# Overlapping the start of the MLP down projection with the end of the up projection: early loads of the first w2 blocks, per-bank PSUM release, and earlier operand splits

A Trainium2 kernel in raw Bass, reviewed for correctness before it was run.

## The reference

~~~python
import jax, jax.numpy as jnp
from jax import lax
import numpy as np
D_MODEL = 1024
BATCH = 1
SEQ = 1024
DEPTH = 2
N_MIXERS = 2
N_LAYERS_A = (DEPTH + 1) // 2
N_LAYERS_B = DEPTH // 2
D_FF = 4 * D_MODEL
EPS = 1e-6
CHUNK = 128
A_WIDTH = 2 * D_MODEL
A_GROUPS = 8
A_GROUP_DIM = A_WIDTH // A_GROUPS
B_HEADS = 16
B_HEAD_DIM = D_MODEL // B_HEADS
Q_BLOCK = 128
kernel_name = "hybrid_gmlp_stickbreaking_trunk"
def rms_norm(x, g):
    xf = x.astype(jnp.float32)
    y = xf * lax.rsqrt(jnp.mean(xf * xf, axis=-1, keepdims=True) + EPS)
    return (y * g.astype(jnp.float32)).astype(x.dtype)
def layer_norm(x, g, b):
    xf = x.astype(jnp.float32)
    mu = jnp.mean(xf, axis=-1, keepdims=True)
    xc = xf - mu
    y = xc * lax.rsqrt(jnp.mean(xc * xc, axis=-1, keepdims=True) + EPS)
    return (y * g.astype(jnp.float32) + b.astype(jnp.float32)).astype(x.dtype)
def chunked_gmlp(x, w_in, v_g, v_b, w_s, b_s, w_out):
    bn, s, _ = x.shape
    z = jax.nn.gelu(x @ w_in, approximate=False)
    u, v = jnp.split(z, 2, axis=-1)
    v = layer_norm(v, v_g, v_b)
    nc = s // CHUNK
    v = v.reshape(bn, nc, CHUNK, A_GROUPS, A_GROUP_DIM)
    causal = jnp.tril(jnp.ones((CHUNK, CHUNK), dtype=bool))
    w_causal = jnp.where(causal[None], w_s, jnp.zeros_like(w_s)).astype(v.dtype)
    mixed = jnp.einsum('gts,bcsgd->bctgd', w_causal, v)
    mixed = mixed + b_s.T.astype(v.dtype)[None, None, :, :, None]
    gated = u * mixed.reshape(bn, s, A_WIDTH)
    return gated @ w_out
def stick_breaking_attention(x, w_qkv, w_out):
    bn, s, _ = x.shape
    qkv = (x @ w_qkv).reshape(bn, s, 3, B_HEADS, B_HEAD_DIM)
    q, k, v = qkv[:, :, 0], qkv[:, :, 1], qkv[:, :, 2]
    scale = B_HEAD_DIM ** -0.5
    outs = []
    for blk in range(s // Q_BLOCK):
        q0 = blk * Q_BLOCK
        kv_len = q0 + Q_BLOCK
        qb = q[:, q0:kv_len]
        kb = k[:, :kv_len]
        vb = v[:, :kv_len]
        z = jnp.einsum('bthd,bshd->bhts', qb, kb).astype(jnp.float32) * scale
        t_pos = q0 + jnp.arange(Q_BLOCK)[:, None]
        s_pos = jnp.arange(kv_len)[None, :]
        causal = s_pos < t_pos
        log_keep = jnp.where(causal, jax.nn.log_sigmoid(-z), 0.0)
        survive = lax.cumsum(log_keep, axis=log_keep.ndim - 1, reverse=True) - log_keep
        log_a = jax.nn.log_sigmoid(z) + survive
        a = jnp.where(causal, jnp.exp(log_a), 0.0)
        outs.append(jnp.einsum('bhts,bshd->bthd', a.astype(vb.dtype), vb))
    o = jnp.concatenate(outs, axis=1).reshape(bn, s, D_MODEL)
    return o @ w_out
def squared_relu_mlp(x, w1, w2):
    return jnp.square(jax.nn.relu(x @ w1)) @ w2
def setup_inputs(seed: int = 0) -> dict:
    key = jax.random.key(seed)
    ks = jax.random.split(key, 16)
    f32 = jnp.float32
    def nrm(k, shape, scale):
        return jax.random.normal(k, shape, f32) * scale
    x = jax.random.normal(ks[0], (BATCH, SEQ, D_MODEL), f32)
    norm_mix_pre = 1.0 + nrm(ks[1], (DEPTH, D_MODEL), 0.02)
    norm_mix_post = 1.0 + nrm(ks[2], (DEPTH, D_MODEL), 0.02)
    norm_ffn_pre = 1.0 + nrm(ks[3], (DEPTH, D_MODEL), 0.02)
    norm_ffn_post = 1.0 + nrm(ks[4], (DEPTH, D_MODEL), 0.02)
    a_w_in = nrm(ks[5], (N_LAYERS_A, D_MODEL, 2 * A_WIDTH), D_MODEL ** -0.5)
    a_v_g = 1.0 + nrm(ks[6], (N_LAYERS_A, A_WIDTH), 0.02)
    a_v_b = nrm(ks[7], (N_LAYERS_A, A_WIDTH), 0.02)
    a_w_s = nrm(ks[8], (N_LAYERS_A, A_GROUPS, CHUNK, CHUNK), CHUNK ** -0.5)
    a_b_s = 1.0 + nrm(ks[9], (N_LAYERS_A, A_GROUPS, CHUNK), 0.01)
    a_w_out = nrm(ks[10], (N_LAYERS_A, A_WIDTH, D_MODEL), A_WIDTH ** -0.5)
    b_w_qkv = nrm(ks[11], (N_LAYERS_B, D_MODEL, 3 * D_MODEL), D_MODEL ** -0.5)
    b_w_out = nrm(ks[12], (N_LAYERS_B, D_MODEL, D_MODEL), D_MODEL ** -0.5)
    mlp_w1 = nrm(ks[13], (DEPTH, D_MODEL, D_FF), D_MODEL ** -0.5)
    mlp_w2 = nrm(ks[14], (DEPTH, D_FF, D_MODEL), D_FF ** -0.5)
    return {"x": x, "norm_mix_pre": norm_mix_pre, "norm_mix_post": norm_mix_post,
            "norm_ffn_pre": norm_ffn_pre, "norm_ffn_post": norm_ffn_post,
            "a_w_in": a_w_in, "a_v_g": a_v_g, "a_v_b": a_v_b, "a_w_s": a_w_s,
            "a_b_s": a_b_s, "a_w_out": a_w_out, "b_w_qkv": b_w_qkv, "b_w_out": b_w_out,
            "mlp_w1": mlp_w1, "mlp_w2": mlp_w2}
def reference(x, norm_mix_pre, norm_mix_post, norm_ffn_pre, norm_ffn_post,
              a_w_in, a_v_g, a_v_b, a_w_s, a_b_s, a_w_out,
              b_w_qkv, b_w_out, mlp_w1, mlp_w2):
    for i in range(DEPTH):
        h = rms_norm(x, norm_mix_pre[i])
        j = i // N_MIXERS
        if i % N_MIXERS == 0:
            m = chunked_gmlp(h, a_w_in[j], a_v_g[j], a_v_b[j], a_w_s[j], a_b_s[j], a_w_out[j])
        else:
            m = stick_breaking_attention(h, b_w_qkv[j], b_w_out[j])
        x = x + rms_norm(m, norm_mix_post[i])
        h = rms_norm(x, norm_ffn_pre[i])
        f = squared_relu_mlp(h, mlp_w1[i], mlp_w2[i])
        x = x + rms_norm(f, norm_ffn_post[i])
    return x
_drawn_inputs = setup_inputs
def setup_inputs(seed=0):
    import zlib
    import numpy as np
    out = dict(_drawn_inputs(seed))
    spreads = {}
    factors = {'norm_mix_post': 2.898,
     'norm_ffn_pre': 3.342,
     'norm_ffn_post': 10.38,
     'a_v_g': 33.901,
     'a_v_b': 33.476,
     'a_b_s': 49.698}
    for name, (base, spread) in spreads.items():
        noise = np.random.default_rng([zlib.crc32(name.encode()), seed]).standard_normal(out[name].shape)
        drawn = base * np.exp(spread * noise) if base else spread * noise
        out[name] = __import__('jax').numpy.asarray(drawn.astype(out[name].dtype))
    for name, factor in factors.items():
        out[name] = (out[name] * factor).astype(out[name].dtype)
    return out
~~~

## The kernel before

This version passed the check below.

Parts that the change does not touch are left out, as marked.

~~~python
from contextlib import ExitStack
import concourse.bass as bass
import concourse.mybir as mybir
from concourse.alu_op_type import AluOpType as ALU
F32, F32R, BF16 = mybir.dt.float32, mybir.dt.float32r, mybir.dt.bfloat16
ACT = mybir.ActivationFunctionType
P = 128
D = 1024
TOK = 1024
NT = TOK // P
KT = D // P
FF = 4 * D
AW = 2 * D
GROUPS = 8
UC = 256
US = KT * UC
HALF = 512
HEADS, HD = 16, 64
EPS = 1e-6
SCALE = HD ** -0.5
MASKED = -1.0e30
PASSES = ((0, 0), (0, 1), (1, 0))
CH_A, CH_M = AW // UC, FF // UC
U_V = 0
U_A = U_V + AW // UC
U_V2 = U_A + 2 * CH_A
U_QK = U_V2 + D // UC
U_O = U_QK + 2 * D // UC
U_END = U_O + D // UC
FI_V = 0
FI_A = FI_V + NT * AW // UC
FI_V2 = FI_A + 4 * CH_A
FI_QK = FI_V2 + NT * D // UC
FI_O = FI_QK + 4 * 2 * D // UC
FI_END = FI_O + NT * D // UC
HB = 2 * NT
BI_SET = 0
BI_A = BI_SET + 4
BI_END = BI_A + 4 * CH_A + 16 * (CH_A - 1)
TAIL = BI_A + 20 * (CH_A - 2) + 8
AI_A = 0
# ... lines 42 to 49 left out
UP = up_order()
UP_N = len(UP)
UP_AT = places(UP)
LEAVE = [x for x in UP[:8] if x != (1, 2)] + [(1, 2)] + UP[8:]
COPY_AT = places([x for x in UP if x[1] in (1, 5, 6)])
SUM_AT = places([x for x in LEAVE if x[1] in (3, 2, 7)])
OUT_AT = places([x for x in LEAVE if x[1] in (3, 2, 7, 4)])
COPY_N, SUM_N, OUT_N = len(COPY_AT), len(SUM_AT), len(OUT_AT)
ASUM_AT = places([(c, s) for c, p in UP if p in (4, 7) for s in ((4,) if p == 4 else (3, 1, 2))])
ASUM_N = len(ASUM_AT)
UP_BANK = {0: dict(A=0, B=1, C=5, D=4), 1: dict(A=6, B=7, C=2, D=3)}
CHAIN = {1: "A", 6: "A", 7: "A", 4: "A", 5: "C", 3: "C", 2: "B"}
W_ORDER = (1, 2, 4, 3)
W_OF = {5: 1, 6: 2, 3: 4, 7: 3}
W_SUM_N = 4 * (CH_M - 1)
SLOT = {2: 0, 3: 1, 1: 2, 7: 3, 4: 4, 5: 5, 6: 6}
HALF_T = NT // 2
QUADS = [(p, t) for t in range(HALF_T) for p in (1, 2)]
QUADS += [(p, i) for i in (0, 1) for p in (5, 6, 3, 7, 4)]
QUADS += [(p, i) for p in (5, 6, 3, 7, 4) for i in (2, 3)]
QUAD_AT = places(QUADS)
QUAD_N = len(QUADS)
# ... lines 72 to 75 left out
KU = 4
UNITS = CH_M // KU
DOWN_P = (1, 5, 6, 3, 2, 7, 4)
STEPS = 7 * UNITS
# ... lines 80 to 84 left out
    return seq
DOWN = down_order()
DOWN_N = len(DOWN)
DOWN_AT = places(DOWN)
def down_dst(n, tp):
    p = DOWN_P[n % 7]
    return {1: (tp, 0), 2: (tp, 0), 6: (tp, 1), 3: (tp, 1), 5: (tp + 4, 1), 7: (tp + 4, 1), 4: (tp + 4, 0)}[p]
def down_bank(n, tp):
    return tp + (4 if DOWN_P[n % 7] in (5, 3, 2) else 0)
def down_before(x, same):
    k = DOWN_AT[x]
    return max([m for m in range(k) if same(*DOWN[m]) == same(*x)], default=None)
def finishes(t):
    after = {0: DOWN_AT[(STEPS - 4, 0)], 1: DOWN_AT[(STEPS - 3, 1)], 2: DOWN_AT[(STEPS - 4, 2)], 3: DOWN_AT[(STEPS - 3, 3)],
             4: DOWN_AT[(STEPS - 2, 0)], 5: DOWN_AT[(STEPS - 1, 1)], 6: DOWN_AT[(STEPS - 2, 2)], 7: DOWN_AT[(STEPS - 1, 3)]}
    return range(after[t], after[t + 1] if t < NT - 1 else DOWN_N)
def wait(eng, sem, value):
    if isinstance(value, int) and value <= 0:
        return
# ... lines 104 to 121 left out
QP = NT // 2
GH = QP * (QP + 1) // 2
ORDER = (0, 1, 3, 2)
# ... lines 125 to 131 left out
def build(nc, x, g_mix_pre, g_mix_post, g_ffn_pre, g_ffn_post, w_in, v_g, v_b, w_s, b_s, w_aout,
          w_qkv, w_bout, w1, w2, out):
    ctx = ExitStack()
    with ctx:
        def sem(name):
            return ctx.enter_context(nc.semaphore(name))
# ... lines 138 to 147 left out
        base = place[0]
        def kb(name, shape, dt, k):
            return at(name, shape, dt, base + k * 1024)
        hT = [at("hT_hi", [P, KT, TOK], F32R), at("hT_lo", [P, KT, TOK], F32R)]
# ... lines 152 to 205 left out
        H = [{p: [kb(f"h{layer}_{p}{s}", [P, 4, HALF], F32R, k + 8 * n) for n, s in enumerate(("hi", "lo"))]
              for p, k in zip((1, 5, 6, 3, 2, 7, 4), ks)}
             for layer, ks in enumerate(((168, 0, 16, 32, 48, 96, 112), (168, 0, 16, 32, 96, 48, 112)))]
        W = {p: [kb(f"wu_{p}{s}", [P, 4, P], F32R, 136 + 4 * k + 2 * n) for n, s in enumerate(("hi", "lo"))]
             for k, p in enumerate((1, 2, 5, 6, 3, 7, 4))}
        raw1 = [kb("raw1_0", [P, KT, P], F32, 164), kb("raw1_1", [P, KT, P], F32, 64)]
        S = {1: at("s1", [P, 4, P], F32, o_mix), 2: kb("s2", [P, 4, P], F32, 216), 3: kb("s3", [P, 4, P], F32, 212), 4: kb("s4", [P, 4, P], F32, 214)}
        t2_tmp = [kb(f"t2_tmp{n}", [P, HALF], F32, 208 + 2 * n) for n in range(2)]
        e_buf = {1: kb("e1", [P, HALF], F32, 200), 5: kb("e5", [P, HALF], F32, 202), 6: kb("e6", [P, HALF], F32, 204)}
        r_buf = [kb("r0", [P, HALF], F32, 206), kb("r1", [P, HALF], F32, 76)]
        a_out = kb("a_out", [P, 7, HALF], F32, 184)
        a21 = kb("a21", [P, HALF], F32, 198)
        ring_w = [[kb(f"rw{n}_{s}", [P, KU, HALF], F32R, k + 8 * m) for m, s in enumerate(("hi", "lo"))]
                  for n, k in enumerate((0, 32, 96))]
        ring_a = [[kb(f"ra{n}_{s}", [P, KU, HALF], F32R, k + 16 + 8 * m) for m, s in enumerate(("hi", "lo"))]
                  for n, k in enumerate((0, 32, 96))]
        blk = {x: kb(f"blk_{x}", [P, KU, HALF], F32, k) for x, k in (("11", 128), ("12", 136), ("22", 144), ("21", 152), ("t", 208))}
        a_raw = [kb(f"a_raw{n}", [P, KU, HALF], F32, 168 + 8 * n) for n in range(2)]
        DOWN_W = {1: blk["11"], 5: blk["t"], 6: blk["11"], 3: blk["22"], 2: blk["21"], 7: blk["12"], 4: blk["t"]}
        psum = ctx.enter_context(nc.psum_tensor("psum", [P, 8, HALF], F32))
        z_ps = [psum[:, 2 * b:2 * b + 2, :].rearrange("p a n -> p (a n)") for b in range(2)]
        xres = [nc.dram_tensor(f"x_res{n}", (TOK, D), F32, kind="Internal").ap() for n in range(3)]
        v_dram = nc.dram_tensor("v_gelu", (AW // UC, P, NT * UC), F32, kind="Internal").ap()
        qk_dram = [nc.dram_tensor(f"qk_{s}", (2 * D, TOK), F32R, kind="Internal").ap() for s in ("hi", "lo")]
        a_dram = nc.dram_tensor("a_forms", (CH_M, P, 7 * HALF), F32, kind="Internal").ap()
        v2_dram = nc.dram_tensor("v_heads", (HEADS // 2, P, NT * 2 * HD), F32, kind="Internal").ap()
        def rows(ap):
# ... lines 233 to 341 left out
        def up_src(c, p):
# ... lines 343 to 345 left out
            return up_raw(c, f)[:, 4 * k:4 * k + 4, :]
        def up_ready(layer, c, p):
            return UP_N * layer + UP_AT[(c, p)] + 1
        def h_piece(i, half):
# ... lines 350 to 361 left out
        def _(sp):
            def unit(n, src, dst):
                wait(sp, unit_ready, n * 2)
                sp.dma_start(dst, src).then_inc(unit_landed, 16)
            def load_x(b, t):
                if t >= 4:
# ... lines 368 to 437 left out
            def load_up(layer, c):
                if c >= 2:
                    sp.wait_ge(up_lo, max(up_ready(layer, c - 2, p) for p in range(1, 8)))
                if c % 2 == 0:
                    sp.dma_start(stage_c, cols(mlp_w1[layer], c)).then_inc(up_in[0], 16)
# ... lines 443 to 445 left out
            def load_up_half(layer, c, f):
                if c == 1:
                    if f == 0:
                        before_up(sp, layer)
                    else:
                        sp.wait_ge(quad_psum, QUAD_N * (layer + 1))
                src = mlp_w1[layer].rearrange("(k p) f -> p k f", p=P)[:, :, c * UC + f * P:c * UC + (f + 1) * P]
                sp.dma_start(raw1[f][:], src).then_inc(up_in[1 + f], 16)
            def boundary_up(b, layer):
                for t in range(NT):
# ... lines 456 to 459 left out
                    if t + 4 < NT:
                        load_x(b, t + 4)
                load_up_half(layer, 1, 1)
            def store_a(layer, c, n):
                last = (c, {0: 4, 1: 3, 2: 2}[n])
                sp.wait_ge(a_sum, ASUM_N * layer + ASUM_AT[last] + 1)
                at0, at1 = ((0, 2), (2, 4), (4, 7))[n]
                sp.dma_start(a_dram[c][:, at0 * HALF:at1 * HALF],
                             a_out[:, at0:at1, :].rearrange("p s n -> p (s n)")).then_inc(a_stored[n], 16)
            def load_block(layer, v, x):
                n = 7 * (layer * UNITS + v)
                t = 4 * (layer * UNITS + v)
                if v == 0:
                    if x == "11":
                        sp.wait_ge(up_lo, max(up_ready(layer, CH_M - 2, p) for p in range(1, 8)))
                    else:
                        sp.wait_ge(up_psum, up_ready(layer, CH_M - 1, {"12": 2, "22": 6, "21": 7}[x]))
                else:
                    sp.wait_ge(down_w_lo, n - 7 + {"11": 3, "22": 4, "21": 5, "12": 6}[x])
                    sp.wait_ge(t_sum, t)
                r, d = int(x[0]) - 1, int(x[1]) - 1
                src = mlp_w2[layer].rearrange("(c f p) n -> p c f n", p=P, f=2)[:, KU * v:KU * v + KU, r, d * HALF:(d + 1) * HALF]
                sp.dma_start(blk[x][:], src).then_inc(blk_in[x], 16)
            def load_a(layer, n):
                v, p, at_ = n // 7, DOWN_P[n % 7], STEPS * layer + n
                if n < 2:
                    sp.wait_ge(up_psum, up_ready(layer, CH_M - 1, 1))
                else:
                    sp.wait_ge(down_a_lo, at_ - 1)
                if n % 7 == 0:
                    for g in range(3):
                        sp.wait_ge(a_stored[g], 16 * (layer * CH_M + KU * (v + 1)))
                src = a_dram[KU * v:KU * v + KU].rearrange("c p (s n) -> p c s n", s=7)[:, :, SLOT[p], :]
                sp.dma_start(a_raw[n % 2][:], src).then_inc(a_in[n % 2], 16)
            def mlp_loads(layer):
                load_up(layer, 2)
                for c in range(1, CH_M):
                    store_a(layer, c - 1, 1) if c == 1 else None
                    if c == 1:
                        store_a(layer, 0, 2)
                    store_a(layer, c - 1, 0)
                    if c + 2 < CH_M:
                        load_up(layer, c + 2)
                    if c == CH_M - 1:
                        load_block(layer, 0, "11")
                        load_a(layer, 0)
                        load_a(layer, 1)
                        load_block(layer, 0, "22")
                        load_block(layer, 0, "12")
                    store_a(layer, c, 1)
                    store_a(layer, c, 2)
                load_block(layer, 0, "21")
                store_a(layer, CH_M - 1, 0)
                for n in range(2, STEPS):
                    load_a(layer, n)
                    v, j = n // 7, n % 7
                    if v + 1 < UNITS and j in (3, 4, 5, 6):
                        load_block(layer, v + 1, {3: "11", 4: "22", 5: "21", 6: "12"}[j])
                    if n == STEPS - 4:
                        sp.wait_ge(up_out, OUT_N * (layer + 1))
                        load_g(2 * layer + 2)
                        for t in range(4):
# ... lines 522 to 571 left out
        def _(pool):
# ... lines 573 to 603 left out
            def w_forms(layer):
                a = {x: up_raw(0, int(x[1]) - 1)[:, 4 * int(x[0]) - 4:4 * int(x[0]), :] for x in ("11", "21", "12", "22")}
                n = 4 * layer
                pool.wait_ge(up_in[0], 16 * (layer * (CH_M // 2) + 1))
                if layer == 0:
                    pool.wait_ge(gate, 8 * CH_A)
                else:
                    pool.wait_ge(down_w_lo, STEPS)
                pool.tensor_tensor(S[1][:], a["12"], a["22"], ALU.add).then_inc(ws_pool, 1)
            def w_forms_rest(b, layer):
# ... lines 614 to 621 left out
            def up_split(layer, c, p):
                pool.wait_ge(up_hi, up_ready(layer, c, p))
                pool.tensor_tensor(W[p][1][:], up_src(c, p), W[p][0][:].bitcast(F32), ALU.subtract).then_inc(up_lo, 1)
            def h_forms(b, layer, i):
                n = 8 * layer + 4 * i
                q = QUAD_N * layer
                pool.wait_ge(pre, 2 * (NT * b + i + 5))
                pool.wait_ge(quad_psum, q + QUAD_AT[(1, i)] + 1)
                pool.tensor_tensor(h_piece(i, 0), h_piece(i + 4, 0), h_piece(i, 0), ALU.subtract).then_inc(tsum_pool, 1)
                pool.wait_ge(tsum_pool, n + 1)
                pool.tensor_tensor(t2_tmp[i][:], h_piece(i + 4, 1), h_piece(i, 0), ALU.subtract).then_inc(tsum_pool, 1)
                pool.tensor_tensor(h_piece(i + 4, 0), h_piece(i + 4, 1), h_piece(i + 4, 0), ALU.subtract).then_inc(tsum_pool, 1)
                pool.wait_ge(tsum_pool, n + 2)
                pool.wait_ge(quad_psum, q + QUAD_AT[(2, i)] + 1)
                pool.tensor_tensor(h_piece(i, 1), h_piece(i, 1), t2_tmp[i][:], ALU.subtract).then_inc(tsum_pool, 1)
            def mlp_boundary(b, layer):
# ... lines 638 to 647 left out
                up_split(layer, 1, 1)
                up_split(layer, 1, 2)
                w_forms_rest(b, layer)
                for c, p in UP[4:]:
                    up_split(layer, c, p)
                for n in range(STEPS - 1):
                    down_w_split(layer, n)
            def down_w_split(layer, n):
                pool.wait_ge(down_w_hi, STEPS * layer + n + 1)
                src, w = DOWN_W[DOWN_P[n % 7]], ring_w[n % 3]
                for k in range(KU):
                    ins = pool.tensor_tensor(w[1][:, k, :], src[:, k, :], w[0][:, k, :].bitcast(F32), ALU.subtract)
                ins.then_inc(down_w_lo, 1)
            lo_units(U_V + 2, U_V2)
            mlp_boundary(1, 0)
            add_x(2, 0, 2)
            down_w_split(0, STEPS - 1)
            add_x(2, 2)
            lo_units(U_V2, U_O, wq, stage_q)
# ... lines 667 to 687 left out
        def _(pe):
# ... lines 689 to 727 left out
            def quad(b, layer, p, i):
# ... lines 729 to 737 left out
                if quad_before(q) is not None:
                    pe.wait_ge(quad_lo, QUAD_N * layer + quad_before(q) + 1)
                src = quad_src(p, i)
                for j in range(4):
                    mm = pe.transpose(psum[:, quad_bank(q), j * P:(j + 1) * P], src[:, j * P:(j + 1) * P], ident[:])
                mm.then_inc(quad_psum, 1)
            def ready(n):
                pe.wait_ge(unit_ready, n * 2 + 2)
            ACT_EV, DVE_EV = (act_evac, 0), (dve_evac, FI_V2)
# ... lines 747 to 841 left out
            def up_product(layer, c, p):
                pe.wait_ge(up_lo, up_ready(layer, c, p))
                if p in (6, 3, 7):
                    pe.wait_ge(up_copy, COPY_N * layer + COPY_AT[(c, {6: 1, 3: 5, 7: 6}[p])] + 1)
                elif p == 4:
                    pe.wait_ge(up_sum, SUM_N * layer + SUM_AT[(c, 7)] + 1)
                elif c >= 2:
                    pe.wait_ge(up_out, OUT_N * layer + OUT_AT[(c - 2, {1: 4, 2: 2, 5: 3}[p])] + 1)
                bank = UP_BANK[c % 2][CHAIN[p]]
                n = 0
                for k in range(4):
                    for sw, sh in PASSES:
# ... lines 854 to 856 left out
                        n += 1
                mm.then_inc(up_psum, 1)
            def mlp_up(b, layer):
                pe.wait_ge(quad_lo, QUAD_N * layer + NT)
                up_product(layer, 0, 1)
                up_product(layer, 0, 2)
                if layer == 0:
                    pe.wait_ge(back_evac, BI_END)
                for p in (5, 6, 3, 7, 4):
                    quad(b, layer, p, 0)
                up_product(layer, 1, 1)
                for p in (5, 6, 3, 7, 4):
                    quad(b, layer, p, 1)
                up_product(layer, 1, 2)
                for p, i in QUADS[NT + 10:]:
                    quad(b, layer, p, i)
                for c, p in UP[4:]:
                    if c == 0 and p in (5, 6, 3, 7):
                        pe.wait_ge(quad_lo, QUAD_N * layer + QUAD_AT[(p, 3)] + 1)
                    elif (c, p) == (1, 5):
                        pe.wait_ge(quad_lo, QUAD_N * (layer + 1))
                    up_product(layer, c, p)
            def down_product(layer, n, tp):
                at_ = STEPS * layer + n + 1
                if tp == 0:
                    pe.wait_ge(down_w_lo, at_)
                    pe.wait_ge(down_a_lo, at_)
                before = down_before((n, tp), down_bank)
                if before is not None:
                    pe.wait_ge(down_acc, DOWN_N * layer + before + 1)
                else:
                    pe.wait_ge(up_out, OUT_N * (layer + 1))
                p = DOWN_P[n % 7]
                m = 0
                for k in range(KU):
                    for sa, sw in PASSES:
                        mm = pe.matmul(psum[:, down_bank(n, tp), :], ring_a[n % 3][sa][:, k, tp * P:(tp + 1) * P],
                                       ring_w[n % 3][sw][:, k, :],
                                       start=(p in (1, 2, 5) and m == 0), stop=(p in (4, 2, 3) and m == 11),
                                       skip_group_check=True)
                        m += 1
                mm.then_inc(down_psum, 1)
            def mlp_down(layer, turn):
                for n, tp in DOWN:
                    down_product(layer, n, tp)
                    if turn:
                        after = {(STEPS - 3, 3): 0, (STEPS - 2, 1): 1, (STEPS - 1, 1): 2, (STEPS - 2, 3): 3, (STEPS - 1, 3): 4}
                        if (n, tp) in after:
                            t = after[(n, tp)]
                            if t < 2:
                                x = (STEPS - 3, 2 * t + 1)
                                pe.wait_ge(down_acc, DOWN_N * layer + DOWN_AT[x] + 1)
                            transposes(2, t)
# ... lines 910 to 1009 left out
        def _(act):
            def hi(n, b, w=wt, raw=stage):
                act.wait_ge(unit_landed, n * 16 + 16)
                act.activation(w[b][0][:], raw[:], ACT.Copy).then_inc(unit_hi, 1)
            def square_m(b, t):
                n = NT * (b - 1) + t
# ... lines 1016 to 1021 left out
                wait(act, m_sq, n)
                act.wait_ge(x_sq, NT * b + max(0, t - 1) if b < 4 else NT * 4)
                act.activation(junk[:], acc[:, t, :], ACT.Square, accum_out=ss[:, 0, t:t + 1]).then_inc(m_sq, 1)
                act.wait_ge(m_sq, n + 1)
# ... lines 1026 to 1038 left out
            def take_hi(b, t):
                for q in range(2):
                    act.wait_ge(hT_psum, HB * (1 if b else 0) + 2 * t + q + 1)
                    act.activation((hT2 if b else hT)[0][:, 4 * q:4 * q + 4, t * P:(t + 1) * P],
                                   psum[:, hT_bank(b, t) + q, :].rearrange("p (k n) -> p k n", k=4),
                                   ACT.Copy).then_inc(front_hi, 1)
            def quad_take(layer, p, i):
                q = QUAD_AT[(p, i)]
                act.wait_ge(quad_psum, QUAD_N * layer + q + 1)
                act.activation(H[layer][p][0][:, :, i * P:(i + 1) * P],
                               psum[:, quad_bank(q), :].rearrange("p (k n) -> p k n", k=4), ACT.Copy).then_inc(quad_hi, 1)
            def up_take(layer, c, p):
                if c:
                    act.wait_ge(up_psum, up_ready(layer, c - 1, p))
                if p in W_OF:
                    w_sum_done(act, layer, c, W_OF[p])
                else:
                    up_raw_in(act, layer, c, 1 if p == 4 else 0)
                act.activation(W[p][0][:], up_src(c, p), ACT.Copy).then_inc(up_hi, 1)
            def boundary(b):
                for t in range(NT):
# ... lines 1060 to 1062 left out
                    if b < 4:
# ... lines 1064 to 1067 left out
                        if t == NT - 2:
                            act.wait_ge(down_a_lo, STEPS)
                            hi(U_V2, 0, wq, stage_q)
                if b < 4:
# ... lines 1072 to 1106 left out
            def up_copy_out(layer, c, p):
                act.wait_ge(up_psum, up_ready(layer, c, p))
                if c:
                    act.wait_ge(up_sum, SUM_N * layer + SUM_AT[(c - 1, {1: 2, 5: 7, 6: 3}[p])] + 1)
                bank = UP_BANK[c % 2][CHAIN[p]]
                act.activation(e_buf[p][:], psum[:, bank, :], ACT.Copy).then_inc(up_copy, 1)
            def up_relu_out(layer, c, p):
                n = OUT_AT[(c, p)]
                if p == 4:
                    act.wait_ge(up_psum, up_ready(layer, c, p))
                else:
                    act.wait_ge(up_sum, SUM_N * layer + SUM_AT[(c, p)] + 1)
                if n >= 2:
                    act.wait_ge(up_out, OUT_N * layer + n - 1)
                bank = UP_BANK[c % 2][{3: "C", 2: "B", 7: "D", 4: "A"}[p]]
                act.activation(r_buf[n % 2][:], psum[:, bank, :], ACT.Relu).then_inc(up_relu, 1)
            def down_take(layer, n):
                g, v, p = STEPS * layer + n, layer * UNITS + n // 7, DOWN_P[n % 7]
                if n >= 3:
                    act.wait_ge(down_psum, DOWN_N * layer + max(DOWN_AT[(n - 3, tp)] for tp in range(HALF_T)) + 1)
                else:
                    last = ((5, 6), (3, 2, 7), (7, 4))[n]
                    act.wait_ge(up_psum, max(up_ready(layer, CH_M - 1, x) for x in last))
                act.wait_ge(a_in[n % 2], 16 * (layer * (STEPS // 2) + n // 2 + 1))
                act.activation(ring_a[n % 3][0][:], a_raw[n % 2][:], ACT.Copy).then_inc(down_a_hi, 1)
                if p in (1, 3, 2):
                    act.wait_ge(blk_in[{1: "11", 3: "22", 2: "21"}[p]], 16 * (v + 1))
                else:
                    act.wait_ge(t_sum, 4 * v + {5: 1, 6: 2, 7: 3, 4: 4}[p])
                act.activation(ring_w[n % 3][0][:], DOWN_W[p][:], ACT.Copy).then_inc(down_w_hi, 1)
            def mlp(b, layer):
                taken = 8
                for c, p in LEAVE:
                    n = UP_AT[(c, p)]
                    if p in (1, 5, 6):
                        up_copy_out(layer, c, p)
                    while n >= 4 and taken < UP_N and UP_AT.get((UP[taken][0] - 1, UP[taken][1]), 0) <= n:
                        up_take(layer, *UP[taken])
                        taken += 1
                    if p in (3, 2, 7, 4):
                        up_relu_out(layer, c, p)
                    if (c, p) == (CH_M - 1, 2):
                        down_take(layer, 0)
                    if (c, p) == (CH_M - 1, 4):
                        down_take(layer, 1)
                for n in range(2, STEPS - 1):
                    down_take(layer, n)
            act.wait_ge(eps_set, 1)
            for t in range(NT + 1):
                if t < NT:
                    square_x(0, t)
                if t:
                    take_hi(0, t - 1)
                if t == 2:
# ... lines 1161 to 1172 left out
            for t in range(NT):
                act.wait_ge(front_psum, FI_V + NT + t + 1)
                act.activation(vring[:, 1, t, :], psum[:, t % 4, 0:UC], ACT.Gelu).then_inc(act_evac, 1)
                if t == 3:
                    for q in range(2):
                        act.wait_ge(back_psum, q + 1)
                        act.activation(wsT[:, 4 * q:4 * q + 4, 0, :], psum[:, 4 + q, :].rearrange("p (g n) -> p g n", g=4),
                                       ACT.Copy).then_inc(ws_hi, 1)
            hi(U_V + 3, 1)
            act.wait_ge(act_evac, FI_V + 2 * NT)
# ... lines 1183 to 1200 left out
            def gate_chunk(c, ab):
# ... lines 1202 to 1205 left out
                if not (isinstance(c, int) and c == 0):
                    act.wait_ge(back_psum, mix_item(c - 1) + 4)
                act.activation(vn[0][:], vst[:], ACT.Copy).then_inc(vn_hi, 1)
                def gelu(j):
                    act.wait_ge(front_psum, c * 4 + (FI_A + j + 1))
                    wait(act, ch_lo, c * 4 + (j - 3))
                    act.activation(ut[:, j, :], psum[:, j, :], ACT.Gelu).then_inc(act_evac, 1)
                def gated_hi(j):
                    act.wait_ge(back_evac, mix_item(c) + (j + 1))
                    act.wait_ge(back_psum, s_end(c - 2, BI_A, 20, 8))
                    act.activation(a_buf[ab][0][:, j % 2, (j // 2) * HALF:(j // 2 + 1) * HALF], ut[:, j, :],
                                   ACT.Copy).then_inc(ch_hi, 1)
                gelu(0)
                gelu(1)
# ... lines 1220 to 1248 left out
            def qk_step(i, last=False):
                for b in range(2):
                    if not (isinstance(i, int) and i == 0):
                        act.wait_ge(qk_out[b], i * 32)
                    for j in range(4):
                        act.wait_ge(front_psum, i * 8 + (FI_QK + 4 * b + j + 1))
                        act.activation(a_buf[b][0][:, j % 2, (j // 2) * HALF:(j // 2 + 1) * HALF], psum[:, j, :],
                                       ACT.Copy).then_inc(front_hi, 1)
                    if not last:
                        hi(i * 2 + (U_QK + b + 2), b, wq, stage_q)
# ... lines 1259 to 1279 left out
            def keys_in(i, n, g):
# ... lines 1281 to 1283 left out
                act.activation(aT[n % 2][:, g * HALF + c0:(g + 1) * HALF], psum[:, 4 + gi % 2, c0:HALF],
                               ACT.Copy).then_inc(aT_in, 1)
            def out_hi(i, r):
                h2, g = r // 2, r % 2
                half = slice(h2 * HD, (h2 + 1) * HD)
                act.wait_ge(av_done, i * (2 * GH) + groups_before(2 * r + 2))
                act.activation(hT[0][half, bass.ds(i, 1), g * HALF:(g + 1) * HALF], psum[half, 6 + g:7 + g, :],
                               ACT.Copy).then_inc(o_hi, 1)
            def att_step(i):
                first, last = isinstance(i, int) and i == 0, isinstance(i, int) and i == HEADS // 2 - 1
# ... lines 1294 to 1318 left out
        def _(dve):
# ... lines 1320 to 1352 left out
            def quad_split(layer, p, i):
                q = QUAD_AT[(p, i)]
                dst = (slice(None), slice(None), slice(i * P, (i + 1) * P))
                dve.wait_ge(quad_hi, QUAD_N * layer + q + 1)
                dve.tensor_tensor(H[layer][p][1][dst], psum[:, quad_bank(q), :].rearrange("p (k n) -> p k n", k=4),
                                  H[layer][p][0][dst].bitcast(F32), ALU.subtract).then_inc(quad_lo, 1)
            def h_forms(b, layer, i):
                n = 8 * layer + 4 * (i - 2)
                q = QUAD_N * layer
                dve.wait_ge(pre, 2 * (NT * b + i + 5))
                dve.wait_ge(quad_psum, q + QUAD_AT[(1, i)] + 1)
                dve.tensor_tensor(h_piece(i, 0), h_piece(i + 4, 0), h_piece(i, 0), ALU.subtract).then_inc(tsum_dve, 1)
                dve.wait_ge(tsum_dve, n + 1)
                dve.wait_ge(quad_psum, q + QUAD_AT[(6, i - 2)] + 1)
                dve.tensor_tensor(t2_tmp[i % 2][:], h_piece(i + 4, 1), h_piece(i, 0), ALU.subtract).then_inc(tsum_dve, 1)
                dve.tensor_tensor(h_piece(i + 4, 0), h_piece(i + 4, 1), h_piece(i + 4, 0), ALU.subtract).then_inc(tsum_dve, 1)
                dve.wait_ge(tsum_dve, n + 2)
                dve.wait_ge(quad_psum, q + QUAD_AT[(2, i)] + 1)
                dve.tensor_tensor(h_piece(i, 1), h_piece(i, 1), t2_tmp[i % 2][:], ALU.subtract).then_inc(tsum_dve, 1)
            def boundary_up(b, layer, finish):
# ... lines 1373 to 1439 left out
            def gate_chunk(c, ab):
                dve.wait_ge(v_in, c * 16 + 16)
                for t in range(NT):
                    ins = dve.tensor_scalar(vst[:, t, :], vst[:, t, :], mv[:, t, 0:1], v_rs[:, t:t + 1],
                                            ALU.subtract, ALU.mult)
                ins.then_inc(vn_nat, 1)
                wait(dve, gate, c * 8)
                for f in range(2):
# ... lines 1448 to 1493 left out
            def w_form(layer, c, s):
                a = {x: up_raw(c, int(x[1]) - 1)[:, 4 * int(x[0]) - 4:4 * int(x[0]), :] for x in ("11", "21", "12", "22")}
                n = W_SUM_N * layer + 4 * (c - 1)
                dve.wait_ge(up_lo, up_ready(layer, c - 1, {1: 5, 2: 6, 4: 3, 3: 7}[s]))
                up_raw_in(dve, layer, c, 0)
                up_raw_in(dve, layer, c, 1)
# ... lines 1500 to 1504 left out
            def up_sum_out(layer, c, p):
                bank = UP_BANK[c % 2]
                dve.wait_ge(up_psum, up_ready(layer, c, p))
                copied = {3: 6, 2: 1, 7: 5}[p]
                dve.wait_ge(up_copy, COPY_N * layer + COPY_AT[(c, copied)] + 1)
                src, dst = psum[:, bank[CHAIN[p]], :], psum[:, bank["D" if p == 7 else CHAIN[p]], :]
                dve.tensor_tensor(dst, src, e_buf[copied][:], ALU.add).then_inc(up_sum, 1)
            def up_square_out(layer, b, c, p):
                n = OUT_AT[(c, p)]
                dve.wait_ge(up_relu, OUT_N * layer + n + 1)
                if p == 3:
                    dst = a21[:]
                else:
                    at_, g = {2: (SLOT[1], 1), 7: (SLOT[4], 2), 4: (SLOT[2], 0)}[p]
                    dst = part(a_out, at_)
                    if c:
                        dve.wait_ge(a_stored[g], 16 * (layer * CH_M + c))
                if c == 0:
                    dve.wait_ge(x_out, 16 * NT * b)
                bank = UP_BANK[c % 2][{3: "C", 2: "B", 7: "D", 4: "A"}[p]]
                dve.tensor_tensor(dst, psum[:, bank, :], r_buf[n % 2][:], ALU.mult).then_inc(up_out, 1)
            def a_form(layer, c, s):
                a11, a12, a22 = part(a_out, SLOT[1]), part(a_out, SLOT[2]), part(a_out, SLOT[4])
                out = {1: 5, 2: 6, 3: 7, 4: 3}[s]
                if c:
                    dve.wait_ge(a_stored[{1: 2, 2: 2, 3: 1, 4: 0}[s]], 16 * (layer * CH_M + c))
                for q in {1: (3, 7), 2: (2,), 3: (2, 3), 4: (4,)}[s]:
                    dve.wait_ge(up_out, OUT_N * layer + OUT_AT[(c, q)] + 1)
                if s in (2, 4):
                    dve.wait_ge(a_sum, ASUM_N * layer + ASUM_AT[(c, s // 2)] + 1)
# ... lines 1535 to 1537 left out
            def block_form(layer, v, s):
                u = layer * UNITS + v
                lo, t = 7 * u, 4 * u
                if s == 1:
                    if v:
                        dve.wait_ge(down_w_lo, lo)
                    else:
                        dve.wait_ge(up_lo, UP_N * (layer + 1))
                    dve.wait_ge(blk_in["11"], 16 * (u + 1))
                    dve.wait_ge(blk_in["12"], 16 * (u + 1))
                    ins = (blk["t"], blk["12"], blk["11"])
                elif s == 2:
                    dve.wait_ge(down_w_lo, lo + 1)
                    dve.wait_ge(blk_in["22"], 16 * (u + 1))
                    dve.wait_ge(t_sum, t + 1)
                    ins = (blk["11"], blk["22"], blk["t"])
                elif s == 3:
                    dve.wait_ge(t_sum, t + 1)
                    ins = (blk["12"], blk["22"], blk["12"])
                else:
                    dve.wait_ge(down_w_lo, lo + 2)
                    dve.wait_ge(blk_in["21"], 16 * (u + 1))
                    dve.wait_ge(t_sum, t + 2)
                    ins = (blk["t"], blk["21"], blk["11"])
                for k in range(KU):
                    got = dve.tensor_tensor(ins[0][:, k, :], ins[1][:, k, :], ins[2][:, k, :], ALU.subtract)
                got.then_inc(t_sum, 1)
            def down_split(layer, n, k):
                dve.wait_ge(down_a_hi, STEPS * layer + n + 1)
                ins = dve.tensor_tensor(ring_a[n % 3][1][:, k, :], a_raw[n % 2][:, k, :], ring_a[n % 3][0][:, k, :].bitcast(F32),
                                        ALU.subtract)
                if k == KU - 1:
                    ins.then_inc(down_a_lo, 1)
            def down_add(layer, n, tp):
                t, half = down_dst(n, tp)
                dst = h_piece(t, half)
                src = psum[:, down_bank(n, tp), :]
                dve.wait_ge(down_psum, DOWN_N * layer + DOWN_AT[(n, tp)] + 1)
                before = down_before((n, tp), down_dst)
                if before is None:
                    dve.tensor_copy(dst, src).then_inc(down_acc, 1)
                else:
                    dve.wait_ge(down_acc, DOWN_N * layer + before + 1)
                    dve.tensor_tensor(dst, src, dst, ALU.add).then_inc(down_acc, 1)
            def mlp(b, layer):
                for c, p in LEAVE:
# ... lines 1584 to 1594 left out
                    if p == 7:
                        a_form(layer, c, 3)
                    if p in (3, 2, 7, 4):
                        up_square_out(layer, b, c, p)
                    if p == 7:
                        a_form(layer, c, 1)
                        a_form(layer, c, 2)
                    if p == 4:
                        a_form(layer, c, 4)
                    if (c, p) == (CH_M - 1, 2):
                        for k in range(KU):
                            down_split(layer, 0, k)
                block_form(layer, 0, 1)
                for k in range(KU):
                    down_split(layer, 1, k)
                block_form(layer, 0, 2)
                for n in range(STEPS - 4):
                    v, j = n // 7, n % 7
                    if j in (0, 1):
                        block_form(layer, v, 3 + j)
                    elif j in (5, 6) and v + 1 < UNITS:
                        block_form(layer, v + 1, j - 4)
                    for tp in range(HALF_T):
                        down_add(layer, n, tp)
# ... lines 1619 to 1640 left out
            with dve.Fori(0, D // UC) as i:
                for b in range(2):
                    for j in range(4):
                        dst = (slice(None), j % 2, slice((j // 2) * HALF, (j // 2 + 1) * HALF))
                        dve.wait_ge(front_hi, i * 8 + (hi_count[0] + 4 * b + j + 1))
                        ins = dve.tensor_tensor(a_buf[b][1][dst], psum[:, j, :], a_buf[b][0][dst].bitcast(F32), ALU.subtract)
                        ins.then_inc(dve_evac, 1)
            hi_count[0] += 4 * 2 * D // UC
            dve.wait_ge(x_out, 16 * NT * 2)
# ... lines 1650 to 1705 left out
INPUTS = ["x", "norm_mix_pre", "norm_mix_post", "norm_ffn_pre", "norm_ffn_post", "a_w_in", "a_v_g", "a_v_b",
          "a_w_s", "a_b_s", "a_w_out", "b_w_qkv", "b_w_out", "mlp_w1", "mlp_w2"]
def kernel(**inputs):
# ... lines 1709 to 1713 left out
    for name in INPUTS:
        a = np.ascontiguousarray(inputs[name])
        arrays[name + "_in"] = a
        ap[name] = nc.dram_tensor(name + "_in", a.shape, F32, kind="ExternalInput").ap()
    y = nc.dram_tensor("y_out", (TOK, D), F32, kind="ExternalOutput").ap()
# ... lines 1719 to 1724 left out
~~~

## The change

The change shortens the turn from the up projection to the down projection in each MLP layer. The first two w2 blocks are fetched well ahead into the idle upper half of the 32 KiB activation buffer, and the first down step's operands are rounded and split while the last up chunk is still running. The tensor engine then runs the first two down tiles just before the last up product. Each PSUM bank is released by its own final square instead of by the end of the whole up phase.

~~~diff
--- before.py
+++ after.py
@@ -90,8 +90,11 @@
     p = DOWN_P[n % 7]
     return {1: (tp, 0), 2: (tp, 0), 6: (tp, 1), 3: (tp, 1), 5: (tp + 4, 1), 7: (tp + 4, 1), 4: (tp + 4, 0)}[p]
 def down_bank(n, tp):
     return tp + (4 if DOWN_P[n % 7] in (5, 3, 2) else 0)
+DOWN_FREE = {0: OUT_AT[(CH_M - 2, 4)] + 1, 1: OUT_AT[(CH_M - 2, 2)] + 1, 2: OUT_AT[(CH_M - 1, 3)] + 1,
+             3: OUT_AT[(CH_M - 1, 7)] + 1, 4: OUT_AT[(CH_M - 2, 7)] + 1, 5: OUT_AT[(CH_M - 2, 3)] + 1,
+             6: OUT_N, 7: OUT_AT[(CH_M - 1, 2)] + 1}
 def down_before(x, same):
     k = DOWN_AT[x]
     return max([m for m in range(k) if same(*DOWN[m]) == same(*x)], default=None)
 def finishes(t):
@@ -219,8 +222,9 @@
                   for n, k in enumerate((0, 32, 96))]
         ring_a = [[kb(f"ra{n}_{s}", [P, KU, HALF], F32R, k + 16 + 8 * m) for m, s in enumerate(("hi", "lo"))]
                   for n, k in enumerate((0, 32, 96))]
         blk = {x: kb(f"blk_{x}", [P, KU, HALF], F32, k) for x, k in (("11", 128), ("12", 136), ("22", 144), ("21", 152), ("t", 208))}
+        early = {x: kb(f"early_{x}", [P, KU, HALF], F32, k) for x, k in (("11", 80), ("12", 88))}
         a_raw = [kb(f"a_raw{n}", [P, KU, HALF], F32, 168 + 8 * n) for n in range(2)]
         DOWN_W = {1: blk["11"], 5: blk["t"], 6: blk["11"], 3: blk["22"], 2: blk["21"], 7: blk["12"], 4: blk["t"]}
         psum = ctx.enter_context(nc.psum_tensor("psum", [P, 8, HALF], F32))
         z_ps = [psum[:, 2 * b:2 * b + 2, :].rearrange("p a n -> p (a n)") for b in range(2)]
@@ -465,16 +469,18 @@
                 sp.wait_ge(a_sum, ASUM_N * layer + ASUM_AT[last] + 1)
                 at0, at1 = ((0, 2), (2, 4), (4, 7))[n]
                 sp.dma_start(a_dram[c][:, at0 * HALF:at1 * HALF],
                              a_out[:, at0:at1, :].rearrange("p s n -> p (s n)")).then_inc(a_stored[n], 16)
+            def load_early(layer, x):
+                sp.wait_ge(quad_psum, QUAD_N * (layer + 1))
+                r, d = int(x[0]) - 1, int(x[1]) - 1
+                src = mlp_w2[layer].rearrange("(c f p) n -> p c f n", p=P, f=2)[:, 0:KU, r, d * HALF:(d + 1) * HALF]
+                sp.dma_start(early[x][:], src).then_inc(blk_in[x], 16)
             def load_block(layer, v, x):
                 n = 7 * (layer * UNITS + v)
                 t = 4 * (layer * UNITS + v)
                 if v == 0:
-                    if x == "11":
-                        sp.wait_ge(up_lo, max(up_ready(layer, CH_M - 2, p) for p in range(1, 8)))
-                    else:
-                        sp.wait_ge(up_psum, up_ready(layer, CH_M - 1, {"12": 2, "22": 6, "21": 7}[x]))
+                    sp.wait_ge(up_psum, up_ready(layer, CH_M - 1, {"22": 6, "21": 7}[x]))
                 else:
                     sp.wait_ge(down_w_lo, n - 7 + {"11": 3, "22": 4, "21": 5, "12": 6}[x])
                     sp.wait_ge(t_sum, t)
                 r, d = int(x[0]) - 1, int(x[1]) - 1
@@ -496,17 +502,19 @@
                 for c in range(1, CH_M):
                     store_a(layer, c - 1, 1) if c == 1 else None
                     if c == 1:
                         store_a(layer, 0, 2)
+                    if c == CH_M - 1:
+                        load_a(layer, 0)
+                        load_a(layer, 1)
                     store_a(layer, c - 1, 0)
                     if c + 2 < CH_M:
                         load_up(layer, c + 2)
+                    if c == CH_M - 2:
+                        load_early(layer, "11")
+                        load_early(layer, "12")
                     if c == CH_M - 1:
-                        load_block(layer, 0, "11")
-                        load_a(layer, 0)
-                        load_a(layer, 1)
                         load_block(layer, 0, "22")
-                        load_block(layer, 0, "12")
                     store_a(layer, c, 1)
                     store_a(layer, c, 2)
                 load_block(layer, 0, "21")
                 store_a(layer, CH_M - 1, 0)
@@ -653,9 +661,9 @@
                 for n in range(STEPS - 1):
                     down_w_split(layer, n)
             def down_w_split(layer, n):
                 pool.wait_ge(down_w_hi, STEPS * layer + n + 1)
-                src, w = DOWN_W[DOWN_P[n % 7]], ring_w[n % 3]
+                src, w = early["11"] if n == 0 else DOWN_W[DOWN_P[n % 7]], ring_w[n % 3]
                 for k in range(KU):
                     ins = pool.tensor_tensor(w[1][:, k, :], src[:, k, :], w[0][:, k, :].bitcast(F32), ALU.subtract)
                 ins.then_inc(down_w_lo, 1)
             lo_units(U_V + 2, U_V2)
@@ -870,8 +878,11 @@
                 up_product(layer, 1, 2)
                 for p, i in QUADS[NT + 10:]:
                     quad(b, layer, p, i)
                 for c, p in UP[4:]:
+                    if (c, p) == (CH_M - 1, 4):
+                        down_product(layer, 0, 0)
+                        down_product(layer, 0, 1)
                     if c == 0 and p in (5, 6, 3, 7):
                         pe.wait_ge(quad_lo, QUAD_N * layer + QUAD_AT[(p, 3)] + 1)
                     elif (c, p) == (1, 5):
                         pe.wait_ge(quad_lo, QUAD_N * (layer + 1))
@@ -884,9 +895,9 @@
                 before = down_before((n, tp), down_bank)
                 if before is not None:
                     pe.wait_ge(down_acc, DOWN_N * layer + before + 1)
                 else:
-                    pe.wait_ge(up_out, OUT_N * (layer + 1))
+                    pe.wait_ge(up_out, OUT_N * layer + DOWN_FREE[down_bank(n, tp)])
                 p = DOWN_P[n % 7]
                 m = 0
                 for k in range(KU):
                     for sa, sw in PASSES:
@@ -896,9 +907,9 @@
                                        skip_group_check=True)
                         m += 1
                 mm.then_inc(down_psum, 1)
             def mlp_down(layer, turn):
-                for n, tp in DOWN:
+                for n, tp in DOWN[2:]:
                     down_product(layer, n, tp)
                     if turn:
                         after = {(STEPS - 3, 3): 0, (STEPS - 2, 1): 1, (STEPS - 1, 1): 2, (STEPS - 2, 3): 3, (STEPS - 1, 3): 4}
                         if (n, tp) in after:
@@ -1119,22 +1130,27 @@
                 if n >= 2:
                     act.wait_ge(up_out, OUT_N * layer + n - 1)
                 bank = UP_BANK[c % 2][{3: "C", 2: "B", 7: "D", 4: "A"}[p]]
                 act.activation(r_buf[n % 2][:], psum[:, bank, :], ACT.Relu).then_inc(up_relu, 1)
-            def down_take(layer, n):
-                g, v, p = STEPS * layer + n, layer * UNITS + n // 7, DOWN_P[n % 7]
+            def down_take_a(layer, n):
                 if n >= 3:
                     act.wait_ge(down_psum, DOWN_N * layer + max(DOWN_AT[(n - 3, tp)] for tp in range(HALF_T)) + 1)
                 else:
                     last = ((5, 6), (3, 2, 7), (7, 4))[n]
                     act.wait_ge(up_psum, max(up_ready(layer, CH_M - 1, x) for x in last))
                 act.wait_ge(a_in[n % 2], 16 * (layer * (STEPS // 2) + n // 2 + 1))
                 act.activation(ring_a[n % 3][0][:], a_raw[n % 2][:], ACT.Copy).then_inc(down_a_hi, 1)
+            def down_take_w(layer, n):
+                v, p = layer * UNITS + n // 7, DOWN_P[n % 7]
                 if p in (1, 3, 2):
                     act.wait_ge(blk_in[{1: "11", 3: "22", 2: "21"}[p]], 16 * (v + 1))
                 else:
                     act.wait_ge(t_sum, 4 * v + {5: 1, 6: 2, 7: 3, 4: 4}[p])
-                act.activation(ring_w[n % 3][0][:], DOWN_W[p][:], ACT.Copy).then_inc(down_w_hi, 1)
+                src = early["11"] if n == 0 else DOWN_W[p]
+                act.activation(ring_w[n % 3][0][:], src[:], ACT.Copy).then_inc(down_w_hi, 1)
+            def down_take(layer, n):
+                down_take_a(layer, n)
+                down_take_w(layer, n)
             def mlp(b, layer):
                 taken = 8
                 for c, p in LEAVE:
                     n = UP_AT[(c, p)]
@@ -1144,12 +1160,15 @@
                         up_take(layer, *UP[taken])
                         taken += 1
                     if p in (3, 2, 7, 4):
                         up_relu_out(layer, c, p)
-                    if (c, p) == (CH_M - 1, 2):
-                        down_take(layer, 0)
-                    if (c, p) == (CH_M - 1, 4):
-                        down_take(layer, 1)
+                    if (c, p) == (CH_M - 1, 6):
+                        down_take_a(layer, 0)
+                    if (c, p) == (CH_M - 1, 3):
+                        down_take_w(layer, 0)
+                    if (c, p) == (CH_M - 1, 7):
+                        down_take_a(layer, 1)
+                down_take_w(layer, 1)
                 for n in range(2, STEPS - 1):
                     down_take(layer, n)
             act.wait_ge(eps_set, 1)
             for t in range(NT + 1):
@@ -1544,17 +1563,17 @@
                     else:
                         dve.wait_ge(up_lo, UP_N * (layer + 1))
                     dve.wait_ge(blk_in["11"], 16 * (u + 1))
                     dve.wait_ge(blk_in["12"], 16 * (u + 1))
-                    ins = (blk["t"], blk["12"], blk["11"])
+                    ins = (blk["t"], blk["12"], blk["11"]) if v else (blk["t"], early["12"], early["11"])
                 elif s == 2:
                     dve.wait_ge(down_w_lo, lo + 1)
                     dve.wait_ge(blk_in["22"], 16 * (u + 1))
                     dve.wait_ge(t_sum, t + 1)
                     ins = (blk["11"], blk["22"], blk["t"])
                 elif s == 3:
                     dve.wait_ge(t_sum, t + 1)
-                    ins = (blk["12"], blk["22"], blk["12"])
+                    ins = (blk["12"], blk["22"], blk["12"] if v else early["12"])
                 else:
                     dve.wait_ge(down_w_lo, lo + 2)
                     dve.wait_ge(blk_in["21"], 16 * (u + 1))
                     dve.wait_ge(t_sum, t + 2)
@@ -1600,14 +1619,15 @@
                         a_form(layer, c, 1)
                         a_form(layer, c, 2)
                     if p == 4:
                         a_form(layer, c, 4)
-                    if (c, p) == (CH_M - 1, 2):
+                    if (c, p) == (CH_M - 1, 6):
                         for k in range(KU):
                             down_split(layer, 0, k)
-                block_form(layer, 0, 1)
-                for k in range(KU):
-                    down_split(layer, 1, k)
+                    if (c, p) == (CH_M - 1, 7):
+                        block_form(layer, 0, 1)
+                        for k in range(KU):
+                            down_split(layer, 1, k)
                 block_form(layer, 0, 2)
                 for n in range(STEPS - 4):
                     v, j = n // 7, n % 7
                     if j in (0, 1):
~~~

## The check

The check is the build for the chip, then a run in the instruction-level simulator with its race detector on. The run must end, and the outputs must be finite and agree with the reference within bounds. The ways it can end:

A. it passes
B. a data race: two accesses to the same memory (SBUF, PSUM or DRAM) that nothing orders, a PSUM bank conflict among them
C. a semaphore race: a wait that different increments can meet, or an increment or clear that is not ordered with a wait and can change what the wait sees
D. deadlock or hang: instructions wait on each other for ever, whether the build finds the cycle, the simulator stops, or the run times out
E. NaN or inf turns up in an output or on the way
F. wrong values: finite, but they differ from the reference by more than the check allows
G. a read of memory that was never written or still holds another tile's data, or an access out of bounds
H. the build refuses the kernel: no space, an operand or instruction that the hardware rules do not allow, or a check of the builder such as low-precision accumulation
I. the chip stops the program with an error

## The review, before the run

**Early w2 blocks, least trusted.** `early` covers 80–88 and 88–96 KiB. The definitions of `h_piece` and `acc` are hidden. The rings, `blk` and `a_raw` leave only 64–96 for 32 KiB of accumulators, and `raw1_1` at 64 and `r1` at 76 reuse the same area. Row-major, `early` is then rows 4–7.
- Fill: `load_early` waits `quad_psum, QUAD_N * (layer + 1)`, so every transpose that reads those rows is done. `raw1_1` already relies on that wait.
- Readers of "11": ACT `down_take_w(0)`, Pool `down_w_split(0)` and DVE form 1. Form 2's waits on `down_w_lo, lo + 1` and `t_sum, t + 1` close all three.
- Readers of "12": forms 1 and 3, both on DVE.
- Reuse: step 0 (p=1) adds into rows 0–3. Rows 4–7 are first written by step 1 (p=5, `(tp + 4, 1)`), after form 3 in DVE order.
- Form 3's read of "12" against `down_add(1, 2)` has no `t_sum` wait of t+3 between them. It rests on DVE program order for a write after a read, with form 4 and several adds between. In-order issue should suffice, but this is the thinnest ordering.

**PSUM release.** Chunk 14 uses A0 B1 C5 D4, and chunk 15 uses A6 B7 C2 D3. Final squares read C for p=3, B for 2, D for 7 and A for 4. `DOWN_FREE` gives banks 0, 1, 4, 5 the chunk-14 squares 4, 2, 7, 3. Banks 2, 3, 7 get chunk-15 squares 3, 7, 2, and bank 6 gets `OUT_N`. All eight match. Earlier ACT reads reach PE through `up_relu` and `up_out`. Tiles (0,0) and (0,1) use banks 0 and 1, while up product (15,4) uses bank 6. The Trainium skill's PSUM page limits a start flag's clear to its own bank, so (15,4) keeps its partial sum.

**Operand regions.** `ring_w[0]` reuses H5 and `ring_a[0]` reuses H6. ACT waits for up products 5 and 6 in `down_take_a(0)` before either write. Step 1 reuses H3 and H2 (H7 in layer 1); its wait names 3, 2 and 7. `a_raw` reuses H1 after `up_ready(15, 1)`.

`blk["t"]` overlays S3 and S4. Form 1 still waits `up_lo, UP_N * (layer + 1)`, even at its earlier place. That wait also frees `stage_c` before form 2 writes `blk["11"]`. Form 3's write to `blk["12"]` over W1 and W2 follows DVE's wait for up product (15,2).

**Deadlock.** Before (15,4), PE needs `down_w_lo` and `down_a_lo` for step 0.
- DVE splits at (15,6) from ACT's copy there. The copy needs `load_a(0)`, which SP now issues ahead of `store_a(14, 0)` and which needs only (15,1) and chunks 0–3 stored.
- ACT takes w at (15,3). Pool reaches that split after `up_split(15, 4)`, which needs product (14,4), not (15,4).
- Form 1 at (15,7) needs the same Pool split.
- `down_take_a(1)` needs 3, 2 and 7, all ahead of (15,4).

`up_order` is hidden, but a_form 3 needs square 2 before p=7 and up_sum 3 needs copy 6. The old takes already required w_form(15,3) by (14,7). No cycle appears.

**Counts.** `load_early` replaces the v=0 loads one for one, 16 each on the same `blk_in`. `down_w_hi` and `down_a_hi` still rise in step order. `DOWN[2:]` needs (0,0),(0,1) first; the DVE loop `for n in range(STEPS - 4)` with `tp` inside, fed by `down_psum` counts, implies it. PE need not wait again on the operands for (0,2).

**Values.** The forms compute the same differences. Step 0 reads `early["11"]` in both ACT and Pool. `blk["11"]` and `blk["12"]` are written by forms 2 and 3 before any v=0 read. The conditional tuple in `down_w_split` parses as intended.

A 0.77, B 0.11, C 0.02, D 0.05, E 0.005, F 0.02, G 0.01, H 0.01, I 0.005
Forecast: A

## The result

The version failed with a data race.

~~~text
RaceCondition: Single-core race (core 0)
WRITE(acc_51) without proper synchronization with prior op READ(early_12_205) which is DVE instruction #761, but this WRITE is only synchronized with DVE instructions through #759.
Prior Instruction I-19612 : DVE TensorTensor out=[dt.float32@blk_12_200_set+512:[[2048, 128], [1, 512]]] in=[dt.float32@blk_22_201_set+512:[[2048, 128], [1, 512]], dt.float32@early_12_205_set+512:[[2048, 128], [1, 512]]] op=AluOpType.subtract 
Current Instruction I-19647 : DVE TensorCopy wait:S[down_psum]>=7 out=[dt.float32@acc_51_set+6656:[[8192, 128], [1, 512]]] in=[dt.float32@psum_set+3072:[[4096, 128], [1, 512]]]  update:S[down_acc]++1
~~~

## The repair

A later version passed the same check. Against the failing version:

~~~diff
--- before.py
+++ after.py
@@ -1588,18 +1588,20 @@
                 if k == KU - 1:
                     ins.then_inc(down_a_lo, 1)
             def down_add(layer, n, tp):
                 t, half = down_dst(n, tp)
                 dst = h_piece(t, half)
                 src = psum[:, down_bank(n, tp), :]
                 dve.wait_ge(down_psum, DOWN_N * layer + DOWN_AT[(n, tp)] + 1)
                 before = down_before((n, tp), down_dst)
                 if before is None:
+                    if n == 1:
+                        dve.wait_ge(t_sum, 4 * UNITS * layer + 3)
                     dve.tensor_copy(dst, src).then_inc(down_acc, 1)
                 else:
                     dve.wait_ge(down_acc, DOWN_N * layer + before + 1)
                     dve.tensor_tensor(dst, src, dst, ALU.add).then_inc(down_acc, 1)
             def mlp(b, layer):
                 for c, p in LEAVE:
                     if p in (3, 2, 7):
                         up_sum_out(layer, c, p)
                     if c == 0:
~~~

## Why

**What the message names.** The write is `dve.tensor_copy(dst, src)` in `down_add`.
- Its source `psum_set+3072` is bank 3072 / 512 = 6.
- Its destination `acc_51_set+6656` is 6 × 1024 + 512, which is accumulator row 6, half 1.
- Step 1 has p = 5. `down_dst` gives `(tp + 4, 1)` and `down_bank` gives tp + 4, so tp = 2.
- The wait `S[down_psum]>=7` carries no layer offset, so this is layer 0, tile (1, 2).

**What it overwrites.** `early["12"]` lies at 88 KiB, and the accumulator fits at 64 KiB. The block therefore begins at element 24 KiB / 4 = 6144. Its k = 1 slice begins at 6656, exactly where the copy's write begins. The prior instruction writes `blk_12_200_set+512` from `blk_22` and `early_12`, which is form 3 at k = 1 in `block_form(0, 0, 3)`.

**What orders the two.** DVE runs form 2, form 3, the four adds of step 0, form 4, and then the adds of step 1. Form 3 increments `t_sum` to 3 only on its last slice. Before the write:
- Form 4 waits `dve.wait_ge(t_sum, t + 2)`, which covers form 2.
- The copy waits only on `down_psum`. PE's tile (1, 2) is the first in bank 6, so it waits on `up_out` and not on `down_acc`.
- Step 1's weights need `t_sum` 1 on ACT, so that path reaches only form 1.

No path carries `t_sum` at 3. If form 3 at k = 1 is #761, its k = 0 slice is #760, and #759 is form 2's last slice. That matches "only synchronized with DVE instructions through #759".

**Why tile (1, 2) is the first to fail.** Tiles (1, 0) and (1, 1) write rows 4 and 5, half 1, which overlay `early["11"]`. DVE reads that block only in form 1, and form 2 waits on form 1 with `dve.wait_ge(t_sum, t + 1)`. Tile (1, 3) would overwrite the k = 3 slice of `early["12"]` with the same gap, but the run stopped before it.

The fault arrived when form 3's operand moved from `blk["12"]` to `early["12"]`. The old buffer at 136 KiB did not share bytes with the accumulator, so form 3's read needed no guard against the adds.

**The repair.** The two added lines are the whole diff: `if n == 1:` and `dve.wait_ge(t_sum, 4 * UNITS * layer + 3)`. UNITS is 16 / 4 = 4, so the value is 3 in layer 0 and 19 in layer 1. That is the count after form 3 of block 0 in each layer.

Form 3 stands earlier in DVE order, so the wait cannot block for ever. It gives the detector a real completion edge, so it is a genuine ordering and not a way round the check. The later version passed.

Rows 6 and 7, half 0, are first written in step 6. They need no such wait: step 5's weights already need `t_sum` 3 on ACT, and that passes through Pool and PE to DVE's `down_psum` wait.

**Not settled.** The run does not show whether the unguarded order would ever give a wrong value.

## On a chip

Probably only the checker objects: both instructions sit in one VectorE queue, with at least twelve printed DVE instructions between the read and the write. The Trainium skill's page "VectorE: DVE Perf Modes" measures stale data between two DVE instructions only for read-after-write, and there one intervening DVE op removes it. Nothing shown ran this order on a chip.

## The review in hindsight

The review found the exact pair and the missing count, then chose A and gave B 0.11. The step that went wrong is "It rests on DVE program order for a write after a read, with form 4 and several adds between. In-order issue should suffice, but this is the thinnest ordering."

It assumed, without checking, that the race detector accepts program order within one engine. Several waits in the code before the change stand where, on that assumption, program order would already have given the order. `down_add` waits on `down_acc`, which only DVE's own adds increment in the printed lines. That wait guards a read after a write. In `block_form`, form 3 waits `t_sum, t + 1` before it overwrites `blk["12"]`, which form 1 read, so a write after a read on DVE already had its own wait. ACT's squares into `junk` wait on their own `m_sq` although a square does not read the result of the one before it.

The same reasoning closed "Reuse: step 0 (p=1) adds into rows 0–3", where it calls the first write to rows 4–7 safe because it comes "after form 3 in DVE order". A missing `t_sum` wait of t+3 was itself the answer under a detector that follows semaphores. The mapping of rows, banks and blocks in the review was correct.

## What to carry to other kernels

When an operand moves into memory that another buffer will reuse, list every reader of the new place and find what stands between each reader's last read and the first overwrite of those bytes, such as a semaphore wait or an explicit drain. Do this for reads and writes on the same engine too: the race detector in this run did not count program order between these two DVE instructions, even with many instructions between. Where several instructions share one increment on the last of them, a later wait on that semaphore must reach that instruction's count to cover them, since waiting for the previous group covers none of them.
